# A change to a kernel

A Trainium2 kernel in Tile for eight cores. Each change is traced through the code before it is run; then its result is given, and at the end why.

## The inputs

From the reference program:

~~~python
D_MODEL = 1024
BATCH = 1
SEQ = 2048
DEPTH = 1
N_META = 16
D_SSM = D_MODEL // 2
D_POOL = D_MODEL - D_SSM
SSM_GROUP = 16
SSM_GROUPS = D_SSM // SSM_GROUP
SSM_STATE = 64
POOL_WINDOWS = (2, 4, 8, 16)
POOL_GROUPS = len(POOL_WINDOWS)
POOL_GROUP_DIM = D_POOL // POOL_GROUPS
D_FF = ((8 * D_MODEL // 3 + 255) // 256) * 256
STEP_MIN = 1e-3
STEP_MAX = 1e-1
EPS = 1e-6
kernel_name = "hymba_s5_multiscale_pool_hybrid"
_first_inputs = setup_float32
_narrow_inputs = setup_float32
~~~

The reference program's inputs, by name, type and shape, before any split over the cores:

~~~text
x: bfloat16 [1, 2048, 1024]
meta_tokens: bfloat16 [16, 1024]
norm1_g: bfloat16 [1, 1024]
w_in: bfloat16 [1, 1024, 1024]
ssm_lambda_re: bfloat16 [1, 32, 64]
ssm_lambda_im: bfloat16 [1, 32, 64]
ssm_log_step: bfloat16 [1, 32]
ssm_b_re: bfloat16 [1, 32, 64, 16]
ssm_b_im: bfloat16 [1, 32, 64, 16]
ssm_c_re: bfloat16 [1, 32, 16, 64]
ssm_c_im: bfloat16 [1, 32, 16, 64]
ssm_d: bfloat16 [1, 32, 16]
ssm_glu_w: bfloat16 [1, 32, 16, 16]
ssm_glu_b: bfloat16 [1, 32, 16]
ssm_norm_g: bfloat16 [1, 512]
pool_w: bfloat16 [1, 4, 128, 128]
pool_scale: bfloat16 [1, 4, 128]
pool_norm_g: bfloat16 [1, 512]
w_out: bfloat16 [1, 1024, 1024]
norm2_g: bfloat16 [1, 1024]
w_gate: bfloat16 [1, 1024, 2816]
w_up: bfloat16 [1, 1024, 2816]
w_down: bfloat16 [1, 2816, 1024]
final_norm_g: bfloat16 [1024]
~~~

## The kernel

This version passes the check below. Parts that the changes do not touch are left out, as marked.

~~~python
import math
from contextlib import ExitStack
import ml_dtypes
import numpy as np
from concourse import bass, mybir
from concourse.libnrt import logical_to_physical_core_id
from concourse.replica_groups import PhysicalAddress, get_dma_mask_from_physical
BF = mybir.dt.bfloat16
F32 = mybir.dt.float32
ACT = mybir.ActivationFunctionType
OP = mybir.AluOpType
GROUPS = [list(range(8))]
EIGHT = ("core_a", "core_b", "hbm")
D = 1024
FF = 2816
NF = FF // 128
EPS = 1e-6
WINDOWS = (2, 4, 8, 16)
TWO_PI = 6.2831850
# ... lines 20 to 26 stand in the diff
def input_shard_spec():
    return {
        "ssm_lambda_re": (None, EIGHT, None),
        "ssm_lambda_im": (None, EIGHT, None),
# ... lines 31 to 39 left out
def _band_tables():
    rows = np.arange(128)
# ... lines 42 to 55 left out
def _body(tc, nc, ins, out, top):
    V, S, G, T = nc.vector, nc.scalar, nc.gpsimd, nc.tensor
# ... lines 58 to 62 left out
    bandh_d = nc.inline_tensor(halo_np, name="band_halo")
# ... lines 64 to 73 left out
    psum = top.enter_context(tc.psum_pool(name="psum", bufs=1))
    def bank(name, tag, dtype=F32, shape=(512,)):
        return psum.tile([128, *shape], dtype, name=name, tag=tag, bufs={"c": 3, "m": 2, "f": 3}[tag])
    def tile(name, shape, dtype=BF, tag=None, bufs=1):
        return a.tile(list(shape), dtype, name=name, tag=tag or name, bufs=bufs)
    x = ins["x"]
    xb = tile("xb", [128, 2, D])
    def load_x(t):
        nc.sync.dma_start(out=xb[:, t, :], in_=x[0, bass.ds(pid * 128 + 1024 * t, 128), :])
    nhalf = tile("nhalf", [128, 4], F32)
    dummy = tile("dummy", [128, 1], F32)
    V.memset(nhalf[:], -0.5)
# ... lines 86 to 104 stand in the diff
    G.dma_start(out=ramp_t[:], in_=ramp_d[:, :])
    G.dma_start(out=bb[:, 0], in_=ins["ssm_b_re"][0].rearrange("(j g) p h -> (g p) j h", g=2))
    G.dma_start(out=bb[:, 1], in_=ins["ssm_b_im"][0].rearrange("(j g) p h -> (g p) j h", g=2))
    for ri, nm in enumerate(("ssm_c_re", "ssm_c_im")):
        cv = ins[nm][0].rearrange("g h p -> (g h) p")
        G.dma_start(out=cn[:, ri], in_=cv.unsqueeze(1).to_broadcast([64, 2, 64]))
    winl = [tile(f"winl{i}", [128, 4, 512], tag=f"S1{i}") for i in range(2)]
# ... lines 112 to 118 stand in the diff
    nc.sync.dma_start(out=xhm[16:32, :], in_=xblk[bass.ds(pid * 8 + 63, 1)].rearrange("o r d -> (o r) d"))
    nc.sync.dma_start(out=xhm[32:48, :], in_=ins["meta_tokens"][:, :])
    wown = tile("wown", [128, 8, 64])
    nc.sync.dma_start(out=wown[:], in_=w_in[:, :, bass.ds(pid * 64, 64)])
# ... lines 123 to 128 stand in the diff
    for par in range(2):
        sl = slice(par * 64, par * 64 + 64)
        nc.sync.dma_start(out=d2[sl, :], in_=ins["ssm_d"][0].rearrange("g (h o) -> (g h) o", o=1))
        nc.sync.dma_start(out=gb[sl, :], in_=ins["ssm_glu_b"][0].rearrange("g (h o) -> (g h) o", o=1))
        nc.sync.dma_start(out=gw[sl, :], in_=ins["ssm_glu_w"][0].rearrange("g h k -> (g h) k"))
    blk_t = tile("blk_t", [128, 8])
    nc.sync.dma_start(out=blk_t[:], in_=blk_d[:, :])
    band = tile("band", [128, 4, 128])
    bandh = tile("bandh", [48, 2, 4, 128])
    nc.sync.dma_start(out=band[:], in_=band_d[:, :, :])
    notfirst = (pid + 7) // 8
    nc.sync.dma_start(out=bandh[:], in_=bandh_d[bass.ds(notfirst, 1)].rearrange("o p t w n -> (o p) t w n"))
    pw = tile("pw", [128, 4, 128])
    nc.sync.dma_start(out=pw[:], in_=ins["pool_w"][0].rearrange("g c d -> c g d"))
    psc = tile("psc", [128, 4])
    nc.sync.dma_start(out=psc[:], in_=ins["pool_scale"][0].rearrange("g d -> d g"))
    gs = tile("gs", [128, 4])
    gp = tile("gp", [128, 4])
    nc.sync.dma_start(out=gp[:], in_=ins["pool_norm_g"][0].rearrange("(k p) -> p k", p=128))
# ... lines 148 to 157 left out
    g2 = tile("g2", [128, 8])
    nc.sync.dma_start(out=g2[:], in_=ins["norm2_g"][0].rearrange("(k p) -> p k", p=128))
    gfin = tile("gfin", [128, D])
    nc.sync.dma_start(out=gfin[:], in_=ins["final_norm_g"][:].partition_broadcast(128))
    sent = []
    def paced(out_ap, in_ap):
        i = nc.sync.dma_start(out=out_ap, in_=in_ap)
        if len(sent) >= IN_FLIGHT:
            tc.add_manual_dep(i.ins, sent[-IN_FLIGHT], SYNC, reason="pace")
# ... lines 167 to 170 left out
    for i, c0 in enumerate(starts):
        wdt = 256 if i == 0 else 512
        wt = tile(f"wgu{i}", [128, 2, 8, wdt])
        wgu.append([(lambda k, co, wt=wt, gu=gu: wt[:, gu, k, co : co + 128]) for gu in range(2)])
        for s0 in range(0, wdt, 256):
            for gu in range(2):
# ... lines 177 to 186 stand in the diff
    V.memset(Bk[:], 0.0)
    stat = tile("stat", [128, 64], F32)
    nstat = [0]
# ... lines 190 to 195 stand in the diff
        V.tensor_scalar(out=tmp[:parts], in0=sumsq, scalar1=1.0 / (n * div), scalar2=EPS, op0=OP.mult, op1=OP.add)
        G.tensor_tensor(out=dst[:parts], in0=tmp[:parts], in1=nhalf[:parts, :w], op=OP.pow)
# ... lines 198 to 213 stand in the diff
        for k in range(8):
# ... lines 215 to 228 stand in the diff
            for m in range(4):
                T.matmul(pu[:, m * 128 : m * 128 + 128], winu[:, k, m, :], n1T[t][:, k, :],
                         start=(k == 0 and m == 0), stop=(k == 7), skip_group_check=True)
        return pu
    def u_send(t, pu, engs):
        uT = tile("uT", [128, 8, 64], tag="uy", bufs=2)
        for r, eng in enumerate(engs):
            eng(
                out=uT[:, 4 * r : 4 * r + 4].rearrange("p m (j c) -> p m j c", j=4),
                in_=pu[:].rearrange("p (m c j r) -> p r m j c", m=4, r=2, j=4)[:, r],
            )
        u2[t] = tile(f"u2_{t}", [128, 8, 64])
        with tc.collective(replica_groups=GROUPS, shared_outs=[u2[t][:]], sems=1) as cc:
            inc = cc.remote_dma_broadcast_einops(
# ... lines 243 to 269 stand in the diff
        for cs, off in ((0, 0.25), (1, 0.0)):
            V.tensor_scalar(out=ph[:, cs, jj, 0:9], in0=ramp_t[:, 0:9], scalar1=turn[:, jj : jj + 1], scalar2=off, op0=OP.mult, op1=OP.add)
    def reduce_turns(cols):
        V.tensor_scalar(out=tab[:, :, :, cols], in0=ph[:, :, :, cols], scalar1=MAGIC, scalar2=-MAGIC, op0=OP.add, op1=OP.add)
        V.tensor_tensor(out=ph[:, :, :, cols], in0=ph[:, :, :, cols], in1=tab[:, :, :, cols], op=OP.subtract)
    def sines(cols):
        S.activation(out=tab[:, :, :, cols], in_=ph[:, :, :, cols], func=ACT.Sin, scale=TWO_PI)
# ... lines 277 to 309 stand in the diff
    V.tensor_scalar(out=nr, in0=Pr[:, :, 1], scalar1=-1.0, scalar2=None, op0=OP.add)
    V.tensor_tensor(out=t0, in0=nr, in1=lrt, op=OP.mult)
    V.tensor_tensor(out=t1, in0=Pi[:, :, 1], in1=li, op=OP.mult)
    V.tensor_tensor(out=t2, in0=Pi[:, :, 1], in1=lrt, op=OP.mult)
    V.tensor_tensor(out=t3, in0=nr, in1=li, op=OP.mult)
    V.tensor_tensor(out=t0, in0=t0, in1=t1, op=OP.add)
    V.tensor_tensor(out=t2, in0=t2, in1=t3, op=OP.subtract)
    V.tensor_tensor(out=crr, in0=t0, in1=den, op=OP.mult)
    V.tensor_tensor(out=cii, in0=t2, in1=den, op=OP.mult)
    bbar = tile("bbar", [128, 2, 2, 16], F32)
    bt = tile("bt", [128, 2, 2, 16], F32)
    crb = crr.unsqueeze(2).to_broadcast([128, 2, 16])
    cib = cii.unsqueeze(2).to_broadcast([128, 2, 16])
    V.tensor_tensor(out=bbar[:, 0], in0=bb[:, 0], in1=crb, op=OP.mult)
    V.tensor_tensor(out=bt[:, 0], in0=bb[:, 1], in1=cib, op=OP.mult)
    V.tensor_tensor(out=bbar[:, 1], in0=bb[:, 1], in1=crb, op=OP.mult)
# ... lines 326 to 344 stand in the diff
            in0=pw_view.unsqueeze(3).to_broadcast([128, 2, n, 16]),
            in1=vec.unsqueeze(2).to_broadcast([128, 2, n, 16]),
            op=OP.mult,
        )
    def spread(dstX, lo, n, ri, pa, pb, op, eng=V):
        for gl in range(2):
            q = slice(gl * 64, gl * 64 + 64)
            for jj in range(2):
                g = 2 * jj + gl
                eng.tensor_tensor(
                    out=dstX[q, ri, jj, lo : lo + n, g * 16 : g * 16 + 16], in0=pa[q, jj], in1=pb[q, jj], op=op
# ... lines 356 to 401 stand in the diff
            started = False
            if t == 0:
                for ri in range(2):
# ... lines 405 to 412 left out
    def intra(t):
        py[t] = bank("py", "c", shape=(128, 4))
        first = True
        for dl in range(4):
            for j in range(dl, 4):
                T.matmul(py[t][:, :, j], Km[:, dl, :], u2[t][:, :, (j - dl) * 16 : (j - dl) * 16 + 16],
# ... lines 419 to 432 stand in the diff
            V.memset(zin[:, :, 0:1], 0.0)
            V.tensor_copy(out=zin[:, :, 1:2], in_=carry[:, jj])
        yield
        V.tensor_tensor(out=zin[:, 0, lo:], in0=r1[:, 0, lo:], in1=r2[:, 1, lo:], op=OP.add)
        V.tensor_tensor(out=zin[:, 1, lo:], in0=r1[:, 1, lo:], in1=r2[:, 0, lo:], op=OP.subtract)
        yield
        V.tensor_tensor_scan(
            out=z.rearrange("p a c -> p (a c)"), data0=decay[:, jj].rearrange("p r c -> p (r c)"),
# ... lines 441 to 455 stand in the diff
                T.matmul(py[t][:, :, j], X2[:, ri, jj, 2 + 2 * j : 4 + 2 * j, :], St[t][:, jj, ri],
                         start=False, stop=(jj == 1 and j == 3 and ri == 1), skip_group_check=True)
    def gelu(t, jh):
        if jh == 0:
# ... lines 460 to 478 stand in the diff
        th, zs = zss[t]
        js = slice(jh * 2, jh * 2 + 2)
        pg = bank("pg", "m", shape=(128, 2))
        T.matmul(pg[:], Gk[:].rearrange("p a b -> p (a b)"), gts[t][:, :, js], start=True, stop=True)
        S.activation(out=th[:, :, js], in_=pg[:], func=ACT.Tanh, scale=0.5, bias=gbh[:])
        V.scalar_tensor_tensor(out=zs[:, :, js], in0=th[:, :, js], scalar=1.0, in1=gts[t][:, :, js], op0=OP.add, op1=OP.mult)
    def y_send(t):
        zs = zss[t][1]
        yT[t] = tile(f"yT{t}", [128, 8, 64], tag="uy", bufs=2)
        with tc.collective(replica_groups=GROUPS, shared_outs=[yT[t][:]], sems=1) as cc:
            inc = cc.remote_dma_broadcast_einops(
                yT[t][:], zs[:].rearrange("p (s c) j -> p s (c j)", s=8), remote_sem=cc.sems[0],
                rearrange="R (q c) S f -> S (R c) q f", sizes={"q": 8},
            )
            cc.wait_inc(cc.sems[0], inc, acquire=[yT[t][:]])
# ... lines 494 to 507 stand in the diff
            T.matmul(pss[:], sq[:, m, :], ones[:], start=(m == 0), stop=(m == 3))
        return pss
    def pool_band(t, tag):
        pb = bank("pb", tag, shape=(4, 128))
        for g in range(4):
            gsl = slice(g * 128, g * 128 + 128)
            T.matmul(pb[:, g], vts[t][:, gsl], band[:, g, :], start=True, stop=False)
            T.matmul(pb[:, g], vh[:, gsl], bandh[:, t, g, :], start=False, stop=True)
        pTs[t] = tile("pT", [128, 4, 128])
        S.copy(out=pTs[t][:], in_=pb[:])
    def pool_proj(t, tag):
        pb2 = bank("pb2", tag, shape=(4, 128))
        for g in range(4):
            T.matmul(pb2[:, g], pw[:, g, :], pTs[t][:, g, :], start=True, stop=True)
        sqp = tile("sqp", [128, 4, 128])
        for g in range(4):
            S.activation(out=sqp[:, g], in_=pb2[:, g], func=ACT.Square, scale=pscf[:, g : g + 1])
        yps[t] = tile("ypT", [128, 4, 128], tag="ypT")
        V.tensor_tensor(out=yps[t][:], in0=pb2[:], in1=pgain[:].unsqueeze(2).to_broadcast([128, 4, 128]), op=OP.mult)
        return sqp
    def pool_rms(t, sqp):
        rps[t] = rstd_of(rms_rows(sqp)[:], 512)
    def pool_out(t, nh, tag):
        cs = slice(nh * 512, nh * 512 + 512)
        po = bank("po", tag)
        for m in range(4):
            T.matmul(po[:], yps[t][:, m, :], wop[:, m, cs], start=(m == 0), stop=(m == 3))
        V.scalar_tensor_tensor(out=h[:, t, cs], in0=po[:], scalar=rps[t], in1=xb[:, t, cs], op0=OP.mult, op1=OP.add)
    mixed = [None, None]
    def mix_in(t):
        sq = tile("sqs", [128, 4, 64, 2], tag="gsq")
        yv = yT[t][:].rearrange("p (r m) f -> p m r f", r=2)
# ... lines 540 to 548 stand in the diff
        po = bank("pos", tag)
        for m in range(4):
# ... lines 551 to 562 stand in the diff
            cs = slice(nh * 512, nh * 512 + 512)
            V.tensor_scalar(out=xn[:, cs], in0=h[:, t, cs], scalar1=r2, scalar2=None, op0=OP.mult)
        yield
# ... lines 566 to 568 left out
        V.tensor_tensor(out=n2T[t][:, 0:5], in0=pt[:, 0:5], in1=g2[:, 0:5].unsqueeze(2).to_broadcast([128, 5, 128]), op=OP.mult)
        for k in range(5, 8):
            S.activation(out=n2T[t][:, k], in_=pt[:, k], func=ACT.Copy, scale=g2f[:, k : k + 1])
    def gate_up(t, f, ffT):
# ... lines 573 to 578 left out
        S.activation(out=sl[:], in_=pf[:, 0, :], func=ACT.Silu)
        V.tensor_tensor(out=ffT[:, f, :], in0=pf[:, 1, :], in1=sl[:], op=OP.mult)
    ov = out[0].rearrange("(t s i) d -> t i s d", t=2, s=8)
# ... lines 582 to 588 stand in the diff
            phys = [logical_to_physical_core_id(arm.logical - rank + r, arm.node_id_4) for r in range(8)]
            masks = [get_dma_mask_from_physical(p, phys[0]) for p in phys]
            if rank == 0:
                if n == 0:
                    cc.wait_entry_barrier(synchronizes=[g[:] for g in gat])
                cc.wait_inc(cc.sems[n], sum(bin(m).count("1") for m in masks[1:]), acquire=[gat[n][:]])
            else:
                to = PhysicalAddress.from_phys(phys[0], node_id=arm.node_id_4)
                cc.remote_dma(
# ... lines 598 to 605 stand in the diff
        for nh in range(2):
            cs = slice(nh * 512, nh * 512 + 512)
            pd = bank("pd", "c")
# ... lines 609 to 698 stand in the diff
        [tile("w5g0", [128, 4, 512], tag="P"), tile("w5g1", [128, 4, 512], tag="Q")],
        [tile(f"w5u{i}", [128, 4, 512], tag=f"S1{i}") for i in range(2)],
    ]
    wgu.append([(lambda k, co, gu=gu: w5[gu][k // 4][:, k % 4, co : co + 128]) for gu in range(2)])
# ... lines 703 to 708 left out
    def load_wd():
        for tag, i in (("S2", 0), ("S3", 1), ("Wst", 5), ("S5", 2), ("zbig", 3), ("S6", 4)):
            f0, f1 = 4 * i, min(NF, 4 * i + 4)
            wdt[i] = tile(f"wd{i}", [128, f1 - f0, D], tag=tag)
            for f in range(f0, f1, 2):
# ... lines 714 to 756 stand in the diff
    ffT[1] = tile("ffT1", [128, NF, 128])
    for f in range(NF):
        gate_up(1, f, ffT[1])
    gfin2 = tile("gfin2", [128, 512], tag="band")
    for nh in range(2):
# ... lines 762 to 768 stand in the diff
    gat = [tile("gat0", [128, 7, D], tag="wgu1")]
    gat += [tile(f"gat{1 + q}", [128, 7, 512], tag=f"wgu{2 + q}") for q in range(2)]
    for g in gat:
# ... lines 772 to 776 stand in the diff
~~~

## The check

Each version is built for the chip and then run in the instruction-level simulator with its race detector on. The run must end, and the outputs must be finite and agree with the reference within bounds. A version can fail by a data race, a semaphore race, a deadlock, NaN or inf, wrong values, a read of memory that it has not written, or a refusal by the build. The simulator fills memory that was never written with NaN and refuses most reads of bytes that still belong to an earlier tile. Tile gives a tile its slot at its first write; tiles of one tag take their slots in the order in which the code first writes them, while other ready work may be reordered; a deadlock over slots is found when the kernel is built. The race detector takes semaphore waits and drains, with what follows from them, as order. Queue order serves between TensorE's matmuls and transposes, except in the row-tile case below; on another engine it does not order a compute instruction's write after an earlier compute instruction's read, whatever the distance. It also counts as data races, when nothing orders them, two engines on one PSUM bank and 32-partition quadrant, reads included; two matmuls from different row tiles of one tiling mode into one bank and quadrant; and two Pool instructions in which different Q7 cores both read or both write the same 16 partitions, the cores being counted from each operand's start partition. A wait on an engine's compute instruction covers its earlier compute instructions. Most reads of SBUF or PSUM bytes last written under another tensor's name are refused, padding included.

## Change 1, to the kernel above

~~~diff
--- before.py
+++ after.py
@@ -20,7 +20,7 @@
 MAGIC = 12582912.0
 GELU_A = 0.7978845608028654
 GELU_B = 0.044715
-NC = 258
+NC = 130
 NP = 9 + NC
 IN_FLIGHT = 3
 SYNC = mybir.DependencyInfo(mybir.DependencyClass.Sync, mybir.DependencyReason.DATA)
@@ -86,19 +86,21 @@
     quarter = tile("quarter", [128, 2], F32)
     V.memset(quarter[:, 0:1], 0.25)
     V.memset(quarter[:, 1:2], 0.0)
+    ones = tile("ones", [128, 1])
+    V.memset(ones[:], 1.0)
+    X1 = tile("X1", [128, 2, 2, 8, 64], tag="Q")
+    V.memset(X1[:], 0.0)
     S.activation(out=dummy[:], in_=nhalf[:, 0:1], func=ACT.Exp)
     load_x(0)
+    g1b = tile("g1b", [128, D], tag="gfin")
+    nc.sync.dma_start(out=g1b[:], in_=ins["norm1_g"][0].partition_broadcast(128))
     ident = tile("ident", [128, 128])
     nc.sync.dma_start(out=ident[:], in_=ident_d[:, :])
     lam = tile("lam", [128, 2, 2])
-    lst = tile("lst", [128, 2])
+    lst = tile("lst", [128, 4])
     nc.scalar.dma_start(out=lam[:, 0, :], in_=ins["ssm_lambda_re"][0].rearrange("(j g) p -> (g p) j", g=2))
+    nc.scalar.dma_start(out=lst[:], in_=ins["ssm_log_step"][0].partition_broadcast(128))
     nc.scalar.dma_start(out=lam[:, 1, :], in_=ins["ssm_lambda_im"][0].rearrange("(j g) p -> (g p) j", g=2))
-    ls = ins["ssm_log_step"][0].rearrange("(j g) -> g j", g=2)
-    for gl in range(2):
-        nc.scalar.dma_start(out=lst[gl * 64 : gl * 64 + 64, :], in_=ls[gl].partition_broadcast(64))
-    g1 = tile("g1", [128, 8])
-    G.dma_start(out=g1[:], in_=ins["norm1_g"][0].rearrange("(k p) -> p k", p=128))
     bb = tile("bb", [128, 2, 2, 16])
     cn = tile("cn", [64, 2, 2, 64])
     ramp_t = tile("ramp_t", [128, NP], F32)
@@ -112,7 +114,6 @@
     w_in = ins["w_in"][0].rearrange("(k p) n -> p k n", p=128)
     for i in range(2):
         nc.sync.dma_start(out=winl[i][:], in_=w_in[:, 4 * i : 4 * i + 4, 0:512])
-    load_x(1)
     xhm = tile("xhm", [48, D], tag="ypT")
     xblk = x[0].rearrange("(b r) d -> b r d", r=16)
     nc.sync.dma_start(out=xhm[0:16, :], in_=xblk[bass.ds((pid * 8 + 127) % 128, 1)].rearrange("o r d -> (o r) d"))
@@ -123,6 +124,8 @@
     winv = tile("winv", [128, 8, 512], tag="S3")
     for i in range(2):
         nc.sync.dma_start(out=winv[:, 4 * i : 4 * i + 4, :], in_=w_in[:, 4 * i : 4 * i + 4, 512:1024])
+        if i == 0:
+            load_x(1)
     d2 = tile("d2", [128, 1])
     gb = tile("gb", [128, 1])
     gw = tile("gw", [128, 16])
@@ -177,10 +180,6 @@
                 for kh in range(2):
                     ks = slice(4 * kh, 4 * kh + 4)
                     paced(wt[:, gu, ks, s0 : s0 + 256], wview[gu][:, ks, c0 + s0 : c0 + s0 + 256])
-    ones = tile("ones", [128, 1])
-    V.memset(ones[:], 1.0)
-    X1 = tile("X1", [128, 2, 2, 8, 64], tag="Q")
-    V.memset(X1[:], 0.0)
     X2 = tile("X2", [128, 2, 2, 10, 64])
     Bk = tile("Bk", [128, 2, 2, 64])
     V.memset(X2[:], 0.0)
@@ -190,6 +189,11 @@
     def scol(n=1):
         nstat[0] += n
         return stat[:, nstat[0] - n : nstat[0]]
+    def rstd_pair(ss):
+        tmp, dst = scol(), scol()
+        V.tensor_scalar(out=tmp, in0=ss[:, 0:1], scalar1=ss[:, 1:2], scalar2=EPS, op0=OP.add, op1=OP.add)
+        G.tensor_tensor(out=dst, in0=tmp, in1=nhalf[:, :1], op=OP.pow)
+        return dst
     def rstd_of(sumsq, n, parts=128, div=1.0):
         w = sumsq.shape[1]
         tmp, dst = scol(w), scol(w)
@@ -198,16 +202,14 @@
         return dst
     n1T, u2, yT, n2T, St, py, pBs, gts, zss, uTs = ([None, None] for _ in range(10))
     winu = tile("winu", [128, 8, 4, 128], tag="S2")
-    g1f = tile("g1f", [128, 8], F32)
     def sumsq_in(src, parts):
         junk = tile("junk", [128, D])
         sq = scol()
         S.activation(out=junk[:parts, :], in_=src, func=ACT.Square, accum_out=sq[:parts])
         return sq
-    def scale_in(src, parts, sq):
-        r = rstd_of(sq[:parts], D, parts)
+    def scale_in(src, parts, r):
         xn = tile("xn", [128, D], tag="xn", bufs=2)
-        V.tensor_scalar(out=xn[:parts, :], in0=src, scalar1=r[:parts], scalar2=None, op0=OP.mult)
+        V.scalar_tensor_tensor(out=xn[:parts, :], in0=src, scalar=r[:parts], in1=g1b[:parts, :], op0=OP.mult, op1=OP.mult)
         return xn
     def transpose_in(xn, parts, dst, tag):
         pt = bank("pt", tag, BF, (8, 128))
@@ -215,14 +217,12 @@
             T.transpose(pt[:, k, :parts], xn[:parts, k * 128 : k * 128 + 128], ident[:parts, :parts])
         S.copy(out=dst[:, 0:4], in_=pt[:, 0:4, :parts])
         V.tensor_copy(out=dst[:, 4:8], in_=pt[:, 4:8, :parts])
-    def scale_winu(ks, eng):
+    def order_winu(ks, eng):
         for k in ks:
-            o = winu[:, k].rearrange("p m (s y) -> p s m y", s=8)
-            i = winl[k // 4][:, k % 4, :].rearrange("p (s m y) -> p s m y", s=8, m=4)
-            if eng is V:
-                V.tensor_scalar(out=o, in0=i, scalar1=g1f[:, k : k + 1], scalar2=None, op0=OP.mult)
-            else:
-                S.activation(out=o, in_=i, func=ACT.Copy, scale=g1f[:, k : k + 1])
+            eng(
+                out=winu[:, k].rearrange("p m (s y) -> p s m y", s=8),
+                in_=winl[k // 4][:, k % 4, :].rearrange("p (s m y) -> p s m y", s=8, m=4),
+            )
     def u_matmul(t):
         pu = bank("pu", "c")
         for k in range(8):
@@ -243,27 +243,26 @@
                 u2[t][:], uT[:], remote_sem=cc.sems[0], rearrange="R (S c) q f -> S (q c) R f"
             )
             cc.wait_inc(cc.sems[0], inc, acquire=[u2[t][:]])
-    def scale_winv():
-        for k in range(8):
-            S.activation(out=winv[:, k, :], in_=winv[:, k, :], func=ACT.Copy, scale=g1f[:, k : k + 1])
+    wm = bank("wm", "f")
+    zeros = X1[:].rearrange("p a b c d -> p (a b c d)")
+    for _ in range(18):
+        T.matmul(wm[:], zeros[:, 0:128], zeros[:, 0:512], start=True, stop=True)
     pr = tile("pr", [128, 48], F32)
     stp, lrt, alr, turn, den, crr, cii, t0, t1, t2 = (pr[:, 2 * i : 2 * i + 2] for i in range(10))
     chunk_turn, nr, li, t3 = pr[:, 20:22], pr[:, 22:24], pr[:, 24:26], pr[:, 26:28]
-    sq0 = sumsq_in(xb[:, 0, :], 128)
-    S.activation(out=stp, in_=lst[:], func=ACT.Exp)
-    V.tensor_copy(out=g1f[:], in_=g1[:])
+    st4 = tile("st4", [128, 4], F32)
+    S.activation(out=st4[:], in_=lst[:], func=ACT.Exp)
     V.tensor_scalar(out=lrt, in0=lam[:, 0, :], scalar1=-1e-4, scalar2=None, op0=OP.min)
-    V.tensor_copy(out=li, in_=lam[:, 1, :])
     V.tensor_tensor(out=t0, in0=lrt, in1=lrt, op=OP.mult)
-    V.tensor_tensor(out=t1, in0=li, in1=li, op=OP.mult)
-    V.tensor_tensor(out=den, in0=t0, in1=t1, op=OP.add)
-    V.reciprocal(out=den, in_=den)
-    r0 = rstd_of(sq0[:], D)
+    for gl in range(2):
+        q = slice(gl * 64, gl * 64 + 64)
+        V.tensor_copy(out=stp[q], in_=st4[q].rearrange("p (j g) -> p g j", g=2)[:, gl])
     V.tensor_tensor(out=alr, in0=lrt, in1=stp, op=OP.mult)
-    V.scalar_tensor_tensor(out=turn, in0=lam[:, 1, :], scalar=1.0 / (2 * math.pi), in1=stp, op0=OP.mult, op1=OP.mult)
     pmag = tile("pmag", [128, 2, 9], F32)
     for jj in range(2):
         S.activation(out=pmag[:, jj, :], in_=ramp_t[:, 0:9], func=ACT.Exp, scale=alr[:, jj : jj + 1])
+    sq0 = sumsq_in(xb[:, 0, :], 128)
+    V.scalar_tensor_tensor(out=turn, in0=lam[:, 1, :], scalar=1.0 / (2 * math.pi), in1=stp, op0=OP.mult, op1=OP.mult)
     ph = tile("ph", [128, 2, 2, NP], F32, tag="ffT1")
     tab = tile("tab", [128, 2, 2, NP], F32)
     for jj in range(2):
@@ -277,33 +276,46 @@
     S.activation(out=dummy[:], in_=nhalf[:, 0:1], func=ACT.Sin)
     reduce_turns(slice(0, 9))
     sines(slice(0, 9))
+    xg = tile("xg", [128, D])
+    V.tensor_tensor(out=xg[:], in0=xb[:, 0, :], in1=g1b[:], op=OP.mult)
+    r0 = rstd_of(sq0[:], D)
     V.tensor_scalar(out=t2, in0=turn, scalar1=8.0, scalar2=None, op0=OP.mult)
     V.tensor_scalar(out=t3, in0=t2, scalar1=MAGIC, scalar2=-MAGIC, op0=OP.add, op1=OP.add)
     V.tensor_tensor(out=chunk_turn, in0=t2, in1=t3, op=OP.subtract)
     xn0 = tile("xn", [128, D], tag="xn", bufs=2)
     for hh in range(2):
         cs = slice(hh * 512, hh * 512 + 512)
-        V.tensor_scalar(out=xn0[:, cs], in0=xb[:, 0, cs], scalar1=r0, scalar2=None, op0=OP.mult)
+        V.tensor_scalar(out=xn0[:, cs], in0=xg[:, cs], scalar1=r0, scalar2=None, op0=OP.mult)
     n1T[0] = tile("n1T0", [128, 8, 128], tag="nT0")
     n1hT = tile("n1hT", [128, 8, 48])
     n1T[1] = tile("n1T1", [128, 8, 128], tag="nT1")
-    scale_winu(range(0, 4), V)
+    order_winu((0, 1), V.tensor_copy)
     transpose_in(xn0, 128, n1T[0], "m")
-    scale_winu((4, 5, 6), V)
-    scale_winu((7,), S)
+    order_winu((2, 3, 4), V.tensor_copy)
+    order_winu((5,), S.copy)
+    order_winu((6, 7), G.tensor_copy)
+    decay = tile("decay", [128, 2, 2, 130], F32)
+    for jj in range(2):
+        G.tensor_scalar(out=decay[:, jj], in0=ramp_t[:, 9:139].unsqueeze(1).to_broadcast([128, 2, 130]), scalar1=0.5, scalar2=pmag[:, jj, 8:9], op0=OP.is_gt, op1=OP.mult)
     pu = u_matmul(0)
+    sqh = sumsq_in(xhm[:], 48)
+    for jj in range(2):
+        for cs in range(2):
+            S.activation(out=ph[:, cs, jj, 9:], in_=ramp_t[:, 9:], func=ACT.Identity, scale=chunk_turn[:, jj : jj + 1], bias=quarter[:, cs : cs + 1])
     pc = bank("pc", "f", BF, (2, 64))
     for ri in range(2):
         T.transpose(pc[:, ri, :], cn[:, ri, :, :], ident[:64, :64])
-    sqh = sumsq_in(xhm[:], 48)
-    sq1 = sumsq_in(xb[:, 1, :], 128)
+    u_send(0, pu, (S.copy, S.copy))
     Ct = tile("Ct", [128, 2, 2, 16], F32)
     for gl in range(2):
         q = slice(gl * 64, gl * 64 + 64)
         S.copy(out=Ct[q], in_=pc[q].rearrange("p r (j g h) -> p r j g h", j=2, g=2)[:, :, :, gl, :])
-    xnh = scale_in(xhm[:], 48, sqh)
-    xn1 = scale_in(xb[:, 1, :], 128, sq1)
-    u_send(0, pu, (S.copy, V.tensor_copy))
+    rh0 = rstd_of(sqh[:48], D, 48)
+    sq1 = sumsq_in(xb[:, 1, :], 128)
+    V.tensor_copy(out=li, in_=lam[:, 1, :])
+    V.tensor_tensor(out=t1, in0=li, in1=li, op=OP.mult)
+    V.tensor_tensor(out=den, in0=t0, in1=t1, op=OP.add)
+    V.reciprocal(out=den, in_=den)
     pw_t = tile("pw_t", [128, 2, 2, 9], F32)
     V.tensor_tensor(out=pw_t[:], in0=tab[:, :, :, 0:9], in1=pmag[:].unsqueeze(1).to_broadcast([128, 2, 2, 9]), op=OP.mult)
     Pr, Pi = pw_t[:, 0], pw_t[:, 1]
@@ -326,19 +338,6 @@
     V.tensor_tensor(out=bt[:, 1], in0=bb[:, 0], in1=cib, op=OP.mult)
     V.tensor_tensor(out=bbar[:, 0], in0=bbar[:, 0], in1=bt[:, 0], op=OP.subtract)
     V.tensor_tensor(out=bbar[:, 1], in0=bbar[:, 1], in1=bt[:, 1], op=OP.add)
-    transpose_in(xnh, 48, n1hT, "m")
-    V.tensor_tensor(out=wown[:], in0=wown[:], in1=g1[:].unsqueeze(2).to_broadcast([128, 8, 64]), op=OP.mult)
-    transpose_in(xn1, 128, n1T[1], "m")
-    pu1 = u_matmul(1)
-    for jj in range(2):
-        for cs in range(2):
-            S.activation(out=ph[:, cs, jj, 9:], in_=ramp_t[:, 9:], func=ACT.Identity, scale=chunk_turn[:, jj : jj + 1], bias=quarter[:, cs : cs + 1])
-    scale_winv()
-    pm = bank("pm", "m", shape=(8,))
-    for par in range(2):
-        for k in range(8):
-            T.matmul(pm[par * 64 : par * 64 + 64, :], wown[:, k, :], n1hT[:, k, 32 + par : 48 : 2], start=(k == 0), stop=(k == 7))
-    u2m = tile("u2m", [128, 4, 2])
     def outer(dst, pw_view, vec, n, eng=V):
         eng.tensor_tensor(
             out=dst,
@@ -356,46 +355,50 @@
                 )
     prod = tile("prod", [128, 4, 2, 8, 16], F32, tag="P")
     rev = lambda p: p[:, :, 7::-1]
+    outer(prod[:, 2], rev(Pr), bbar[:, 1], 8, G)
+    outer(prod[:, 3], rev(Pi), bbar[:, 0], 8, G)
+    spread(X1, 0, 8, 1, prod[:, 2], prod[:, 3], OP.add, G)
     outer(prod[:, 0], rev(Pr), bbar[:, 0], 8)
     outer(prod[:, 1], rev(Pi), bbar[:, 1], 8)
     spread(X1, 0, 8, 0, prod[:, 0], prod[:, 1], OP.subtract)
-    outer(prod[:, 2], rev(Pr), bbar[:, 1], 8)
-    outer(prod[:, 3], rev(Pi), bbar[:, 0], 8)
-    spread(X1, 0, 8, 1, prod[:, 2], prod[:, 3], OP.add)
+    prodc = tile("prodc", [128, 4, 2, 9, 16], F32, tag="ffT0")
+    nPi = tile("nPi", [128, 2, 9], F32)
+    outer(prodc[:, 0], Pr, Ct[:, 0], 9, G)
+    outer(prodc[:, 1], Pi, Ct[:, 1], 9, G)
+    spread(X2, 1, 9, 0, prodc[:, 0], prodc[:, 1], OP.subtract, G)
     for gl in range(2):
         q = slice(gl * 64, gl * 64 + 64)
         for jj in range(2):
             g = 2 * jj + gl
             G.tensor_copy(out=Bk[q, :, jj, g * 16 : g * 16 + 16], in_=bbar[q, :, jj, :])
-    V.tensor_copy(out=u2m[:], in_=pm[:].rearrange("p (c j) -> p j c", c=2))
+    xnh = scale_in(xhm[:], 48, rh0)
+    r1 = rstd_of(sq1[:], D)
+    transpose_in(xnh, 48, n1hT, "m")
+    pm = bank("pm", "m", shape=(8,))
+    for par in range(2):
+        for k in range(8):
+            T.matmul(pm[par * 64 : par * 64 + 64, :], wown[:, k, :], n1hT[:, k, 32 + par : 48 : 2], start=(k == 0), stop=(k == 7))
+    u2m = tile("u2m", [128, 4, 2])
     Wst = tile("Wst", [128, 4, 4, 128])
-    ptx = []
-    for ri in range(2):
-        ptx.append(bank("ptx", "f", BF, (8, 128)))
+    def x1_transposes(ri):
+        ptx = bank("ptx", "f", BF, (8, 128))
         for jj in range(2):
             for j in range(4):
-                T.transpose(ptx[ri][:, jj * 4 + j, :], X1[:, ri, jj, 2 * j : 2 * j + 2, :], ident[:])
-    reduce_turns(slice(9, 139))
-    for ri in range(2):
-        (V.tensor_copy if ri == 0 else S.copy)(
-            out=Wst[:, :, 2 * ri : 2 * ri + 2, :], in_=ptx[ri][:].rearrange("p (a b) c -> p b a c", a=2)
-        )
-    sines(slice(9, 139))
+                T.transpose(ptx[:, jj * 4 + j, :], X1[:, ri, jj, 2 * j : 2 * j + 2, :], ident[:])
+        return ptx
+    def evac_ptx(ri, ptx, eng):
+        eng(out=Wst[:, :, 2 * ri : 2 * ri + 2, :], in_=ptx[:].rearrange("p (a b) c -> p b a c", a=2))
+    ptx0 = x1_transposes(0)
+    V.tensor_copy(out=u2m[:], in_=pm[:].rearrange("p (c j) -> p j c", c=2))
+    reduce_turns(slice(9, NP))
+    sines(slice(9, NP))
+    evac_ptx(0, ptx0, V.tensor_copy)
+    xn1 = scale_in(xb[:, 1, :], 128, r1)
     cosc, sinc = tab[:, 0, :, 9:], tab[:, 1, :, 9:]
-    decay = tile("decay", [128, 2, 2, 130], F32)
-    for jj in range(2):
-        G.tensor_scalar(out=decay[:, jj], in0=ramp_t[:, 9:139].unsqueeze(1).to_broadcast([128, 2, 130]), scalar1=0.5, scalar2=pmag[:, jj, 8:9], op0=OP.is_gt, op1=OP.mult)
-    prodc = tile("prodc", [128, 4, 2, 9, 16], F32, tag="ffT0")
-    nPi = tile("nPi", [128, 2, 9], F32)
-    G.tensor_scalar(out=nPi[:], in0=Pi, scalar1=-1.0, scalar2=None, op0=OP.mult)
-    outer(prodc[:, 0], Pr, Ct[:, 0], 9, G)
-    outer(prodc[:, 1], Pi, Ct[:, 1], 9, G)
-    spread(X2, 1, 9, 0, prodc[:, 0], prodc[:, 1], OP.subtract, G)
-    outer(prodc[:, 2], nPi[:], Ct[:, 0], 9, G)
-    outer(prodc[:, 3], Pr, Ct[:, 1], 9, G)
-    spread(X2, 1, 9, 1, prodc[:, 2], prodc[:, 3], OP.subtract, G)
+    nsin = tile("nsin", [128, 2, 1], F32)
     zbig = tile("zbig", [128, 8, 2, 130], F32, tag="zbig")
     carry = tile("carry", [128, 2, 2, 1], F32)
+    cturn = tile("cturn", [128, 2, 2, 1], F32)
     def state_in(t):
         pB = pBs[t] = [bank(f"pB{jj}", "c", shape=(2, 130)) for jj in range(2)]
         for jj in range(2):
@@ -419,14 +422,15 @@
                          start=first, stop=False, skip_group_check=True)
                 first = False
     def chain(t, jj):
-        lo, base = (0, 0) if t == 0 else (2, 128)
+        lo = 0 if t == 0 else 2
         n = 130 - lo
+        R = G if jj == 0 else V
         if jj == 0:
             St[t] = tile("St", [128, 2, 2, 128], bufs=2)
         zin, z, r1, r2 = (zbig[:, 4 * jj + i] for i in range(4))
         Bv = pBs[t][jj][:, :, lo:130]
-        cb = cosc[:, jj, base + lo : base + 130].unsqueeze(1).to_broadcast([128, 2, n])
-        sb = sinc[:, jj, base + lo : base + 130].unsqueeze(1).to_broadcast([128, 2, n])
+        cb = cosc[:, jj, lo:130].unsqueeze(1).to_broadcast([128, 2, n])
+        sb = sinc[:, jj, lo:130].unsqueeze(1).to_broadcast([128, 2, n])
         V.tensor_tensor(out=r1[:, :, lo:], in0=Bv, in1=cb, op=OP.mult)
         V.tensor_tensor(out=r2[:, :, lo:], in0=Bv, in1=sb, op=OP.mult)
         if t == 1:
@@ -441,15 +445,18 @@
             data1=zin.rearrange("p a c -> p (a c)"), initial=0.0, op0=OP.mult, op1=OP.add,
         )
         yield
-        cb = cosc[:, jj, base + 1 : base + 129].unsqueeze(1).to_broadcast([128, 2, 128])
-        sb = sinc[:, jj, base + 1 : base + 129].unsqueeze(1).to_broadcast([128, 2, 128])
-        V.tensor_tensor(out=r1[:, :, 0:128], in0=z[:, :, 1:129], in1=cb, op=OP.mult)
-        V.tensor_tensor(out=r2[:, :, 0:128], in0=z[:, :, 1:129], in1=sb, op=OP.mult)
-        yield
-        V.tensor_tensor(out=St[t][:, jj, 0], in0=r1[:, 0, 0:128], in1=r2[:, 1, 0:128], op=OP.subtract)
-        V.tensor_tensor(out=St[t][:, jj, 1], in0=r1[:, 1, 0:128], in1=r2[:, 0, 0:128], op=OP.add)
+        cb = cosc[:, jj, 1:129].unsqueeze(1).to_broadcast([128, 2, 128])
+        sb = sinc[:, jj, 1:129].unsqueeze(1).to_broadcast([128, 2, 128])
+        R.tensor_tensor(out=r1[:, :, 0:128], in0=z[:, :, 1:129], in1=cb, op=OP.mult)
+        R.tensor_tensor(out=r2[:, :, 0:128], in0=z[:, :, 1:129], in1=sb, op=OP.mult)
+        yield
+        R.tensor_tensor(out=St[t][:, jj, 0], in0=r1[:, 0, 0:128], in1=r2[:, 1, 0:128], op=OP.subtract)
+        R.tensor_tensor(out=St[t][:, jj, 1], in0=r1[:, 1, 0:128], in1=r2[:, 0, 0:128], op=OP.add)
         if t == 0:
-            G.tensor_copy(out=carry[:, jj], in_=z[:, :, 129:130])
+            end, ct = z[:, :, 129:130], cturn[:, jj]
+            V.tensor_scalar(out=ct, in0=end, scalar1=cosc[:, jj, 128:129], scalar2=None, op0=OP.mult)
+            V.scalar_tensor_tensor(out=carry[:, jj, 0], in0=end[:, 1], scalar=nsin[:, jj], in1=ct[:, 0], op0=OP.mult, op1=OP.add)
+            V.scalar_tensor_tensor(out=carry[:, jj, 1], in0=end[:, 0], scalar=sinc[:, jj, 128:129], in1=ct[:, 1], op0=OP.mult, op1=OP.add)
     def state_out(t, jj):
         for j in range(4):
             for ri in range(2):
@@ -460,19 +467,7 @@
             gts[t] = tile("gt", [128, 128, 4], tag="gsq")
         js = slice(jh * 2, jh * 2 + 2)
         y = py[t][:, :, js]
-        if t == 0:
-            S.activation(out=gts[t][:, :, js], in_=y, func=ACT.Gelu_apprx_tanh)
-        else:
-            ysq = tile("ysq", [128, 128, 2], F32)
-            y3 = tile("y3", [128, 128, 2], F32, tag="vh")
-            S.activation(out=ysq[:], in_=y, func=ACT.Square)
-            V.tensor_scalar(out=ysq[:], in0=ysq[:], scalar1=GELU_A * GELU_B, scalar2=GELU_A, op0=OP.mult, op1=OP.add)
-            V.tensor_tensor(out=ysq[:], in0=ysq[:], in1=y, op=OP.mult)
-            yield
-            S.activation(out=ysq[:], in_=ysq[:], func=ACT.Tanh)
-            S.activation(out=y3[:], in_=y, func=ACT.Copy, scale=0.5)
-            V.scalar_tensor_tensor(out=gts[t][:, :, js], in0=ysq[:], scalar=1.0, in1=y3[:], op0=OP.add, op1=OP.mult)
-        yield
+        S.activation(out=gts[t][:, :, js], in_=y, func=ACT.Gelu_apprx_tanh)
     def glu(t, jh):
         if jh == 0:
             zss[t] = (tile("th", [128, 128, 4], tag="thy"), tile("zs", [128, 128, 4]))
@@ -494,14 +489,22 @@
     h = tile("h", [128, 2, D], F32)
     vh = tile("vh", [48, 512])
     vts, pTs, yps, rps = ([None, None] for _ in range(4))
-    def v_rows(lhs_of, parts, dst, tag):
+    def v_halo(tag):
         pv = bank("pv", tag)
         for k in range(8):
-            T.matmul(pv[:parts, :], lhs_of(k), winv[:, k, :], start=(k == 0), stop=(k == 7))
-        S.copy(out=dst, in_=pv[:parts, :])
+            for nh in range(2):
+                T.matmul(pv[nh * 64 : nh * 64 + 48, 0:256], n1hT[:, k, :], winv[:, k, nh * 256 : nh * 256 + 256],
+                         start=(k == 0), stop=(k == 7), skip_group_check=True)
+        for nh in range(2):
+            S.copy(out=vh[:, nh * 256 : nh * 256 + 256], in_=pv[nh * 64 : nh * 64 + 48, 0:256])
     def v_tile(t, tag):
+        pv = bank("pv", tag)
+        for k in range(8):
+            T.matmul(pv[:], n1T[t][:, k, :], winv[:, k, :], start=(k == 0), stop=(k == 7))
+            if k == 3:
+                yield
         vts[t] = tile("vt", [128, 512])
-        v_rows(lambda k: n1T[t][:, k, :], 128, vts[t][:], tag)
+        S.copy(out=vts[t][:], in_=pv[:])
     def rms_rows(sq):
         pss = bank("pss", "m", shape=(1,))
         for m in range(4):
@@ -540,9 +543,9 @@
         ym = tile("ym", [128, 4, 64, 2], tag="thy")
         S.activation(out=sq[:].rearrange("p m f r -> p m r f"), in_=yv, func=ACT.Square)
         V.tensor_tensor(out=ym[:].rearrange("p m f r -> p m r f"), in0=yv, in1=gsh[:].unsqueeze(2).unsqueeze(3).to_broadcast([128, 4, 2, 64]), op=OP.mult)
-        pss = rms_rows(sq[:].rearrange("p m f r -> p m (f r)"))
-        r = rstd_of(pss[:], 512, div=4.0)
-        mixed[t] = (ym[:].rearrange("p m f r -> p m (f r)"), r, scol(2))
+        mixed[t] = [ym[:].rearrange("p m f r -> p m (f r)"), sq[:].rearrange("p m f r -> p m (f r)"), scol(2)]
+    def mix_rms(t):
+        mixed[t][1] = rstd_of(rms_rows(mixed[t][1])[:], 512, div=4.0)
     def mix_out(t, nh, tag):
         ymv, rh, ss = mixed[t]
         cs = slice(nh * 512, nh * 512 + 512)
@@ -551,12 +554,10 @@
             T.matmul(po[:], ymv[:, m, :], wos[:, m, cs], start=(m == 0), stop=(m == 3))
         V.scalar_tensor_tensor(out=h[:, t, cs], in0=po[:], scalar=rh, in1=h[:, t, cs], op0=OP.mult, op1=OP.add)
         junk = tile("junk", [128, D])
-        S.activation(out=junk[:, 0:512], in_=h[:, t, cs], func=ACT.Square, accum_out=ss[:, nh : nh + 1])
+        S.activation(out=junk[:, 0:512], in_=h[:, t, cs], func=ACT.Square, scale=1 / 32, accum_out=ss[:, nh : nh + 1])
     def mix_norm(t, tag):
         ss = mixed[t][2]
-        tot = scol()
-        V.tensor_tensor(out=tot, in0=ss[:, 0:1], in1=ss[:, 1:2], op=OP.add)
-        r2 = rstd_of(tot, D)
+        r2 = rstd_pair(ss)
         xn = tile("xn", [128, D], tag="xn", bufs=2)
         pt = bank("pt2", tag, BF, (8, 128))
         for nh in range(2):
@@ -582,7 +583,7 @@
     def residual(dst, pd, res, ss):
         V.tensor_tensor(out=dst, in0=pd, in1=res, op=OP.add)
         jk = tile("junk", [128, D])
-        S.activation(out=jk[:, 0:512], in_=dst, func=ACT.Square, accum_out=ss)
+        S.activation(out=jk[:, 0:512], in_=dst, func=ACT.Square, scale=1 / 32, accum_out=ss)
     def collect(n, ob, stores):
         for arm in tc.SwitchCoreId([mybir.EngineType.Pool], n=256):
             rank = arm.logical % 8
@@ -598,8 +599,8 @@
                     gat[n][:, rank - 1], ob, remote_sem=cc.sems[n], pid=to.pnc, routing_id=to.rid,
                     dma_engine_mask=masks[rank],
                 )
-        for dst, src in stores:
-            nc.sync.dma_start(out=dst, in_=src)
+        for eng, dst, src in stores:
+            eng.dma_start(out=dst, in_=src)
     def down_rows(t, ffT):
         ss = scol(2)
         ob = tile("ob", [128, D], tag="xn", bufs=2)
@@ -609,90 +610,118 @@
             for f in range(NF):
                 T.matmul(pd[:], ffT[:, f, :], wd(f)[:, cs], start=(f == 0), stop=(f == NF - 1))
             residual(h[:, t, cs], pd[:], h[:, t, cs], ss[:, nh : nh + 1])
-        tot = scol()
-        V.tensor_tensor(out=tot, in0=ss[:, 0:1], in1=ss[:, 1:2], op=OP.add)
-        r = rstd_of(tot, D)
+        r = rstd_pair(ss)
         V.scalar_tensor_tensor(out=ob[:], in0=h[:, t, :], scalar=r, in1=gfin[:], op0=OP.mult, op1=OP.mult)
-        collect(t, ob[:], [(ov[t, :, 0], ob[:]), (ov[t, :, 1:8], gat[t][:])])
-    def down_cols(t, q, ffT, n):
+        collect(t, ob[:], [(nc.sync, ov[t, :, 0], ob[:]), (nc.sync, ov[t, :, 1:8], gat[t][:])])
+    def down_cols(q, fs, pd):
+        for f in fs:
+            for nh in range(2):
+                T.matmul(pd[nh * 64 : nh * 64 + 64, :], ffT[1][:, f, 64 * q : 64 * q + 64], wd(f)[:, nh * 512 : nh * 512 + 512],
+                         start=(f == 0), stop=(f == NF - 1), skip_group_check=True)
+    def out_cols(t, q, pd, n):
         rows = slice(64 * q, 64 * q + 64)
-        pd = bank("pd", "f")
-        for f in range(NF):
-            for nh in range(2):
-                T.matmul(pd[nh * 64 : nh * 64 + 64, :], ffT[:, f, rows], wd(f)[:, nh * 512 : nh * 512 + 512],
-                         start=(f == 0), stop=(f == NF - 1), skip_group_check=True)
         ss = scol()
         residual(hq[:, q, :], pd[:], hq[:, q, :], ss)
-        gq = tile("gq", [128, 512], F32, tag="X2")
+        gq = tile("gq", [128, 512], F32, tag="tab")
         V.tensor_tensor(out=gq[:], in0=hq[:, q, :], in1=gfin2[:], op=OP.mult)
+        yield
         tot = bank("tot", "m", shape=(1,))
         T.matmul(tot[:], pairsum[:], ss, start=True, stop=True)
-        r = rstd_of(tot[:], D)
+        r = rstd_of(tot[:], 1)
         ob = tile("obq", [128, 512], tag="xn", bufs=2)
         V.tensor_scalar(out=ob[:], in0=gq[:], scalar1=r, scalar2=None, op0=OP.mult)
-        stores = []
+        own, got = [], []
         for nh in range(2):
             ps, cs = slice(nh * 64, nh * 64 + 64), slice(nh * 512, nh * 512 + 512)
-            stores.append((ov[t, rows, 0, cs], ob[ps]))
-            stores.append((ov[t, rows, 1:8, cs], gat[n][ps]))
-        collect(n, ob[:], stores)
+            own.append((nc.sync, ov[t, rows, 0, cs], ob[ps]))
+            got.append((nc.scalar if n == 2 and nh else nc.sync, ov[t, rows, 1:8, cs], gat[n][ps]))
+        collect(n, ob[:], own + got)
+        yield
+    v0 = v_tile(0, "f")
+    next(v0)
+    next(v0, None)
+    ptx1 = x1_transposes(1)
+    evac_ptx(1, ptx1, S.copy)
+    state_in(0)
+    transpose_in(xn1, 128, n1T[1], "m")
+    pu1 = u_matmul(1)
     u_send(1, pu1, (S.copy, S.copy))
+    G.tensor_scalar(out=nPi[:], in0=Pi, scalar1=-1.0, scalar2=None, op0=OP.mult)
+    outer(prodc[:, 2], nPi[:], Ct[:, 0], 9)
+    outer(prodc[:, 3], Pr, Ct[:, 1], 9)
+    spread(X2, 1, 9, 1, prodc[:, 2], prodc[:, 3], OP.subtract)
+    V.tensor_scalar(out=nsin[:], in0=sinc[:, :, 128:129], scalar1=-1.0, scalar2=None, op0=OP.mult)
     Km = tile("Km", [128, 4, 128])
     d2f = tile("d2f", [128, 1], F32)
+    V.tensor_copy(out=d2f[:], in_=d2[:])
     pk = bank("pk", "m")
-    for par in range(2):
-        lo = 1 - par
-        for n, (ri, jj) in enumerate(((0, 0), (0, 1), (1, 0), (1, 1))):
-            T.matmul(pk[par * 64 : par * 64 + 64, :], Bk[:, ri, jj, :], X2[:, ri, jj, lo : lo + 8, :], start=(n == 0), stop=(n == 3))
-    V.tensor_copy(out=d2f[:], in_=d2[:])
-    V.scalar_tensor_tensor(out=Km[:, 0, :], in0=ident[:], scalar=d2f[:], in1=pk[:, 0:128], op0=OP.mult, op1=OP.add)
-    S.copy(out=Km[:, 1:4, :], in_=pk[:, 128:512].rearrange("p (a b) -> p a b", a=3))
-    state_in(0)
+    for n, (ri, jj) in enumerate(((0, 0), (0, 1), (1, 0), (1, 1))):
+        for par in range(2):
+            lo = 1 - par
+            T.matmul(pk[par * 64 : par * 64 + 64, :], Bk[:, ri, jj, :], X2[:, ri, jj, lo : lo + 8, :], start=(n == 0), stop=(n == 3), skip_group_check=True)
     Gk = tile("Gk", [128, 8, 16])
     G.tensor_tensor(out=Gk[:], in0=blk_t[:].unsqueeze(2).to_broadcast([128, 8, 16]), in1=gw[:].unsqueeze(1).to_broadcast([128, 8, 16]), op=OP.mult)
     gbh = tile("gbh", [128, 1], F32)
-    list(chain(0, 0))
-    S.activation(out=dummy[:], in_=nhalf[:, 0:1], func=ACT.Gelu_apprx_tanh)
-    v_rows(lambda k: n1hT[:, k, :], 48, vh[:], "f")
-    v_tile(0, "f")
     g2f = tile("g2f", [128, 8], F32)
     pscf = tile("pscf", [128, 4], F32)
     pgain = tile("pgain", [128, 4], F32)
-    list(chain(0, 1))
-    V.tensor_scalar(out=gbh[:], in0=gb[:], scalar1=0.5, scalar2=None, op0=OP.mult)
-    V.tensor_copy(out=pscf[:], in_=psc[:])
     gsh = tile("gsh", [128, 4])
-    V.tensor_scalar(out=gsh[:], in0=gs[:], scalar1=0.5, scalar2=None, op0=OP.mult)
-    V.tensor_tensor(out=pgain[:], in0=psc[:], in1=gp[:], op=OP.mult)
-    V.tensor_copy(out=g2f[:], in_=g2[:])
+    c00 = chain(0, 0)
+    next(c00)
+    next(c00)
+    V.scalar_tensor_tensor(out=Km[:, 0, :], in0=ident[:], scalar=d2f[:], in1=pk[:, 0:128], op0=OP.mult, op1=OP.add)
+    S.copy(out=Km[:, 1:4, :], in_=pk[:, 128:512].rearrange("p (a b) -> p a b", a=3))
+    list(c00)
+    c01 = chain(0, 1)
+    next(c01)
+    S.activation(out=dummy[:], in_=nhalf[:, 0:1], func=ACT.Gelu_apprx_tanh)
+    v_halo("f")
     intra(0)
     pool_band(0, "f")
+    V.tensor_copy(out=pscf[:], in_=psc[:])
+    V.tensor_tensor(out=pgain[:], in0=psc[:], in1=gp[:], op=OP.mult)
+    state_in(1)
+    sqp0 = pool_proj(0, "f")
+    list(c01)
+    V.tensor_scalar(out=gbh[:], in0=gb[:], scalar1=0.5, scalar2=None, op0=OP.mult)
+    V.tensor_scalar(out=gsh[:], in0=gs[:], scalar1=0.5, scalar2=None, op0=OP.mult)
+    V.tensor_copy(out=g2f[:], in_=g2[:])
     state_out(0, 0)
     state_out(0, 1)
+    pool_rms(0, sqp0)
     for jh in range(2):
-        list(gelu(0, jh))
+        gelu(0, jh)
+    c10 = chain(1, 0)
+    next(c10)
+    next(c10)
     for jh in range(2):
         glu(0, jh)
     y_send(0)
-    sqp = pool_proj(0, "f")
-    state_in(1)
-    pool_rms(0, sqp)
-    S.activation(out=dummy[:], in_=nhalf[:, 0:1], func=ACT.Silu)
     pool_out(0, 0, "f")
     pool_out(0, 1, "f")
-    c10 = chain(1, 0)
+    list(c10)
+    intra(1)
+    c11 = chain(1, 1)
+    next(c11)
     mix_in(0)
+    mix_rms(0)
+    next(c11)
     mix_out(0, 0, "f")
+    next(c11)
     mix_out(0, 1, "f")
-    reduce_turns(slice(139, NP))
+    next(c11)
     norm0 = mix_norm(0, "f")
     next(norm0)
-    sines(slice(139, NP))
-    next(c10)
-    v_tile(1, "m")
-    intra(1)
+    list(c11)
+    state_out(1, 0)
+    state_out(1, 1)
+    for jh in range(2):
+        gelu(1, jh)
     list(norm0)
-    pool_band(1, "m")
+    for jh in range(2):
+        glu(1, jh)
+    S.activation(out=dummy[:], in_=nhalf[:, 0:1], func=ACT.Silu)
+    y_send(1)
     ffT = [tile("ffT0", [128, NF, 128]), None]
     c0 = FF - 512
     w5 = [
@@ -714,43 +743,43 @@
                 paced(wdt[i][:, f - f0 : f - f0 + 2], wdv[:, f : f + 2])
     wd = lambda f: wdt[f // 4][:, f % 4]
     def rest():
-        yield from c10
-        yield
-        yield from chain(1, 1)
-        yield
-        state_out(1, 0)
-        yield
-        state_out(1, 1)
+        yield
+        v1 = v_tile(1, "m")
+        next(v1)
+        yield
+        next(v1, None)
+        yield
+        yield
+        pool_band(1, "m")
+        yield
+        mix_in(1)
         yield
         sqp = pool_proj(1, "m")
         yield
-        yield from gelu(1, 0)
+        yield
         pool_rms(1, sqp)
-        glu(1, 0)
-        yield
-        yield from gelu(1, 1)
-        glu(1, 1)
-        y_send(1)
-        yield
-        pool_out(1, 0, "m")
-        yield
-        pool_out(1, 1, "m")
-        yield
-        yield
-        yield
-        mix_in(1)
+        mix_rms(1)
+        yield
+        yield
+        pool_out(1, 0, "c")
+        yield
+        pool_out(1, 1, "c")
         yield
         mix_out(1, 0, "c")
         yield
         mix_out(1, 1, "c")
         yield
-        yield from mix_norm(1, "c")
+        yield
+        n1 = mix_norm(1, "c")
+        next(n1)
+        yield
+        yield
+        yield
+        list(n1)
     extra = rest()
     for f in range(NF):
         gate_up(0, f, ffT[0])
         next(extra, None)
-        if f < 8:
-            next(extra, None)
     for _ in extra:
         pass
     load_wd()
@@ -762,7 +791,7 @@
         nc.sync.dma_start(out=gfin2[nh * 64 : nh * 64 + 64], in_=ins["final_norm_g"][nh * 512 : nh * 512 + 512].partition_broadcast(64))
     pairsum = tile("pairsum", [128, 128], F32, tag="pw")
     nc.sync.dma_start(out=pairsum[:], in_=pair_d[:, :])
-    hq = tile("hq", [128, 2, 512], F32, tag="tab")
+    hq = tile("hq", [128, 2, 512], F32, tag="X2")
     for q in range(2):
         for nh in range(2):
             nc.sync.dma_start(out=hq[nh * 64 : nh * 64 + 64, q, :], in_=h[64 * q : 64 * q + 64, 1, nh * 512 : nh * 512 + 512])
@@ -772,5 +801,11 @@
         G.memset(g[:], 0.0)
     with tc.collective(replica_groups=GROUPS, shared_outs=[g[:] for g in gat], sems=3) as cc:
         down_rows(0, ffT[0])
-        down_cols(1, 0, ffT[1], 1)
-        down_cols(1, 1, ffT[1], 2)
+        pds = [bank("pd", "f") for _ in range(2)]
+        down_cols(0, range(NF), pds[0])
+        outs = [out_cols(1, q, pds[q], 1 + q) for q in range(2)]
+        next(outs[0])
+        down_cols(1, range(10), pds[1])
+        next(outs[0])
+        down_cols(1, range(10, NF), pds[1])
+        list(outs[1])
~~~

### Trace

**Step 1, the diff in order.**
- NC goes 258 to 130, so NP = 139; `ramp_t`, `ph` and `tab` shrink.
- `ones`, `X1` (tag Q) and their memsets move up. `g1b` [128,1024] joins tag gfin. `lst` becomes [128,4]. `g1` and `g1f` go.
- `load_x(1)` moves behind the first half of `winv`.
- New `rstd_pair`; `scale_in` multiplies by `g1b`; `order_winu` only copies, partly on Pool.
- 18 warm-up matmuls go into bank f. `st4`, `xg`, an earlier `decay` and earlier phases appear.
- X1 and X2 halves are split between Pool and Vector; `Bk` copies stay on Pool. `x1_transposes` and `evac_ptx` replace two loops over `ri`.
- `chain` drops `base`, rotates `carry` with `nsin` and `cturn`, and runs its tail on Pool for jj = 0.
- `gelu` is one activation. `v_halo` uses two column tiles. `mix_rms` is split off. Squares take scale 1/32.
- `collect` takes triples; `down_cols` and `out_cols` are split; `gq` takes tag tab and `hq` takes tag X2. The main order is rewritten.

**Step 2, norm gain.** Does each weight still get g1 exactly once? `xg = xb*g1b` followed by `xg*r0` gives tile 0. `scale_in` gives `src*r*g1b` for tile 1 and the halo. `winu`, `winv` and `wown` are now unscaled, and their inputs are `n1T` and `n1hT`. Each product carries one g1.

**Step 3, slot gfin.** `gfin` is loaded in program text before the last `g1b` read, `scale_in(xb[:, 1, :], 128, r1)`. Could that cycle? That read needs `xb` half 1, loaded within the `winv` loop, `r1`, and an `xn` slot freed by the transposes of `xn0`. None of these needs a DMA placed behind gfin. `g1b` is also first written before `gfin`, so the tag order holds.

**Step 4, step sizes.** `st4` columns are group = 2j+g. `rearrange("p (j g) -> p g j", g=2)[:, gl]` gives [64,2] into `stp[q]`, as the old load did. `t0` is written early and read at `den = t0+t1`; between them only `t2`, `t3`, `chunk_turn`, `turn` and `alr` are written, so it survives. `li` is copied before `t1`.

**Step 5, rotation of the carry.** Old tile 1 used phases 128+c; the new one uses c. `zin` is B·e^(-iφ), so the state at global position 129 must be multiplied by e^(+iθ128) to sit at local position 1. Real part: `end[:,0]*cos128 + end[:,1]*nsin`. Imaginary part: `end[:,1]*cos128 + end[:,0]*sin128`. Both signs are right. Index 128 lies within the 130 columns, and `decay` with threshold 0.5 needs ramp 0 in the first column, as before. `nsin` is written before `chain(0, 0)`. The ramp table's own lines are left out; only its width follows NP.

**Step 6, Pool cores.** `outer(prod[:, 2], …, G)` reads `bbar` from partition 0, so core 4 takes 64–79. The copy `in_=bbar[q, :, jj, :]` with q from 64 has core 0 on those same bytes. Is this unordered? Between them stands `spread(X1, 0, 8, 1, prod[:, 2], prod[:, 3], OP.add, G)`, which reads what both outers wrote. The Trainium skill's GPSIMD page says that such a read across cores needs a semaphore wait; Tile supplies one for the tracked read after write. That wait covers both outers before anything later on the queue. The `Bk` copies come later still, after the X2 spread, with lower priority. In that order it closes; whether the scheduler lifts a copy ahead of the spread is left open. Writes: among others, Pool writes X1 ri=1, X2 ri=0 and `Bk` from start 0 or 64.

**Step 7, PSUM in `v_halo`.** Outputs are partitions 0–47 and 64–111 of one bank. `start=(k == 0)` clears quadrants 0–1 for one and 2–3 for the other. The PSUM page makes the clear per bank and written quadrant, so the interleaved groups do not disturb each other. K is 128, so there is one row tile. The copy from 64 to partition 0 has 48 lanes; `vh` is fully written before `pool_band`. `pk` with par inside n, and `down_cols`, split the same way.

**Step 8, bank slots.** Tag c has 3: pu, pB00, pB01, pu1, py0, pB10, pB11, py1. pu1 takes pu's slot after `u_send(0)`. py0 comes after `list(c00)`, which frees pB00. pB10 and pB11 need pu1 (sent) and pB01 (read by `next(c01)`). py1 comes after py0's gelu and pB10's reads. No cycle. Tag f: wm is never read; pc, ptx0, pv, ptx1 and the rest are each drained soon. At the end, two `pd` in f fit.

**Step 9, SBUF tags.** gsq: gt0, sqs0, gt1, sqs1; `mix_rms(0)` precedes `gelu(1, …)`. thy: th0, ym0, th1, ym1; both `mix_out(0, …)` precede `glu(1, 0)`. uy: uT0, uT1, yT0, yT1; two slots, with each send done earlier. `hq` 4096 B in X2's 5120 B, `gq` 2048 B in tab's 2224 B. `xg` adds 2048 B, tab gives back 2048 B and `ysq` 1024 B: no growth.

**Step 10, generators and scales.** `chain` has four yields; `c11` takes four `next`, then `list`. `out_cols` yields after gq and after collect, so leaving `outs[0]` there skips nothing. Scale 1/32 squared is 1/1024, so `rstd_pair` has the mean and `rstd_of(tot[:], 1)` agrees. `stat`: 9 + 4 + 4 + 4 + 4 + 4 + 6 = 35 of 64 columns.

**Step 11, new operands.** Pool reads only SBUF in `order_winu`, in the outers and in the tail of `chain`. `Bv` is the only PSUM input of its Vector instructions. The warm-up reads `X1` after its memset, and the spreads' later writes wait as tracked dependencies.

**Step 12, weighing.** No certain fault was found. The riskiest new access is the Pool read of `bbar` by different cores, closed in the written order by the spread that must wait on both outers. The partition shift in `v_halo` is second. The forecast is that the version passes.

Verdict before the run: it passes the check (chance of passing: 71 in 100).

### Result

The version passed the check.

## Why change 1 passed

A near version deadlocked:

~~~text
concourse.bass_interp.DeadlockException: Deadlock detected!
Tile pB1_675 (needed by I-684, InstMatmult from kernel.py::415) is waiting for a slot of tag 'c' of pool 'psum' (bufs=3); all of that tag's slots are held by pB0_674, pB1_503, py_650.
Tile gfin2_1897 (needed by I-1898, InstDMACopy from kernel.py::792) is waiting for a slot of tag 'band' of pool 'sb' (bufs=1); all of that tag's slots are held by band_159.
Tile pairsum_1900 (needed by I-1901, InstDMACopy from kernel.py::794) is waiting for a slot of tag 'pw' of pool 'sb' (bufs=1); all of that tag's slots are held by pw_164.
[cut]
~~~

From that version to this one (the hunks that bear on the fault; 4 others are left out):

~~~diff
--- before.py
+++ after.py
@@ -676,4 +673,6 @@
     S.copy(out=Km[:, 1:4, :], in_=pk[:, 128:512].rearrange("p (a b) -> p a b", a=3))
     list(c00)
+    c01 = chain(0, 1)
+    next(c01)
     S.activation(out=dummy[:], in_=nhalf[:, 0:1], func=ACT.Gelu_apprx_tanh)
     v_halo("f")
@@ -684,5 +683,5 @@
     state_in(1)
     sqp0 = pool_proj(0, "f")
-    list(chain(0, 1))
+    list(c01)
     V.tensor_scalar(out=gbh[:], in0=gb[:], scalar1=0.5, scalar2=None, op0=OP.mult)
     V.tensor_scalar(out=gsh[:], in0=gs[:], scalar1=0.5, scalar2=None, op0=OP.mult)
~~~

The place most easily broken is tag `"c"`, which has 3 banks. When `state_in(1)` is reached, pB00 and pu1 can be gone, so `py` and the first new `pB0` take two slots. The second new `pB1` needs the slot of tile 0's `pB1`.

Only two instructions read that older bank: the `V.tensor_tensor` lines with `in0=Bv`, which precede the first `yield` of `chain`. The passing version issues them early, with `next(c01)` before `state_in(1)`, so the bank can be released.

The near version had only `list(chain(0, 1))`, after `state_in(1)` and `pool_proj(0, "f")`. Its message fits: `pB1_675` waits while `pB0_674`, `pB1_503` and `py_650` hold all three slots. `pB0_674` is freed by `chain(1, 0)`, later still, and `py_650` by `gelu`, after `state_out(0, 1)`, which needs the same unfinished chain.

The part of the message shown does not name the blocked reader. Likely the reads of `pB1_503` stood behind `pool_proj`'s Vector work, whose matmuls follow the stuck one on TensorE. The lines for `gfin2_1897` and `pairsum_1900` are likely consequences.

The check above has part of the deciding rule, and the message fits it: tiles of one tag get slots in written order, and a cycle is found at build; the cycle also needs Vector and TensorE to keep their written order, since other ready work may be reordered. The near version gave no program.

On a chip. No chip run of this version is shown, and a pass in the simulator leaves that open.

The trace in hindsight. The forecast was right. Step 8 decided it: it has pB11 taking the bank of "pB01 (read by next(c01))", which is the line the near version lacked.

One phrase there is false: "list(c00), which frees pB00". The last reads of that bank come before `chain`'s first `yield`, so the first `next(c00)` frees it. Its list also stops at py1; `pool_out(1, 1, "c")`, `pool_out(1, 0, "c")`, both `mix_out(1, …, "c")`, `mix_norm(1, "c")` and `pd` in `down_rows` use the tag later.

Step 6 left open whether a `Bk` copy could be lifted ahead of the spread, and its "lower priority" was a guess; the pass does not settle that, it shows only that the detector found these accesses ordered in this build's schedule. Step 4 is false in its "only": `stp`, `li` and `t1` are also written between the write of `t0` and its read, but each has its own columns of `pr`, so `t0` does survive. Step 5 rested on left-out ramp lines. Recounts agree: 35 columns, 5120 and 2224 bytes, four yields.

To carry over. When a change moves the first write of a PSUM tile earlier, list the tag's holders at that point and check that the last read of the slot it needs is issued before it, not behind work that waits on it.
